# A change to a kernel

A Trainium2 kernel in Tile. Each change is traced through the code before it is run; then its result is given, and at the end why.

## The inputs

From the reference program:

~~~python
D_MODEL = 1024
BATCH = 1
SEQ = 256
DEPTH = 2
D_FF = 2816
A_GROUPS = 4
A_GROUP_DIM = 128
A_WIDTH = A_GROUPS * A_GROUP_DIM
SGU_CHUNK = 128
B_HEADS = 8
HEAD_DIM = 64
B_WIDTH = B_HEADS * HEAD_DIM
MIX_WIDTH = A_WIDTH + B_WIDTH
IN_WIDTH = 2 * A_WIDTH + 3 * B_WIDTH
DILATED_BRANCHES = ((128, 1), (512, 4), (2048, 16))
HALF_STEPS = 64
ATT_BLOCK = 64
ROPE_THETA = 10000.0
POOL_WINDOWS = (2, 4, 8, 16)
POOL_GROUP_DIM = D_MODEL // len(POOL_WINDOWS)
N_EVEN = (DEPTH + 1) // 2
N_ODD = DEPTH // 2
RMS_EPS = 1e-6
NEG_BIG = -1e30
kernel_name = 'hybrid_sgu_dilated_pool_encoder'
_drawn_inputs = setup_inputs
def setup_inputs(seed: int = 0) -> dict:
    key = jax.random.key(seed)
    ks = jax.random.split(key, 20)
    def nrm(k, shape, sc):
        return jax.random.normal(k, shape, jnp.float32) * sc
    def gain(k, shape):
        return 1.0 + 0.02 * jax.random.normal(k, shape, jnp.float32)
    return {
        'x': nrm(ks[0], (BATCH, SEQ, D_MODEL), 1.0),
        'ffn1_norm': gain(ks[1], (DEPTH, D_MODEL)),
        'ffn1_w_gate': nrm(ks[2], (DEPTH, D_MODEL, D_FF), D_MODEL ** -0.5),
        'ffn1_w_up': nrm(ks[3], (DEPTH, D_MODEL, D_FF), D_MODEL ** -0.5),
        'ffn1_w_down': nrm(ks[4], (DEPTH, D_FF, D_MODEL), D_FF ** -0.5),
        'mix_norm': gain(ks[5], (DEPTH, D_MODEL)),
        'even_w_in': nrm(ks[6], (N_EVEN, D_MODEL, IN_WIDTH), D_MODEL ** -0.5),
        'sgu_norm': gain(ks[7], (N_EVEN, A_GROUPS, A_GROUP_DIM)),
        'sgu_w_spatial': nrm(ks[8], (N_EVEN, A_GROUPS, SGU_CHUNK, SGU_CHUNK), SGU_CHUNK ** -0.5),
        'sgu_b_spatial': 1.0 + 0.1 * jax.random.normal(ks[9], (N_EVEN, A_GROUPS, SGU_CHUNK), jnp.float32),
        'attn_q_norm': gain(ks[10], (N_EVEN, HEAD_DIM)),
        'attn_k_norm': gain(ks[11], (N_EVEN, HEAD_DIM)),
        'even_w_out': nrm(ks[12], (N_EVEN, MIX_WIDTH, D_MODEL), MIX_WIDTH ** -0.5),
        'pool_w_group': nrm(ks[13], (N_ODD, len(POOL_WINDOWS), POOL_GROUP_DIM, POOL_GROUP_DIM), POOL_GROUP_DIM ** -0.5),
        'pool_scale': gain(ks[14], (N_ODD, D_MODEL)),
        'ffn2_norm': gain(ks[15], (DEPTH, D_MODEL)),
        'ffn2_w_gate': nrm(ks[16], (DEPTH, D_MODEL, D_FF), D_MODEL ** -0.5),
        'ffn2_w_up': nrm(ks[17], (DEPTH, D_MODEL, D_FF), D_MODEL ** -0.5),
        'ffn2_w_down': nrm(ks[18], (DEPTH, D_FF, D_MODEL), D_FF ** -0.5),
    }
def setup_inputs(seed=0):
    import zlib
    import numpy as np
    out = dict(_drawn_inputs(seed))
    spreads = {}
    factors = {'ffn1_norm': 4.648,
     'mix_norm': 2.925,
     'sgu_norm': 7.097,
     'attn_q_norm': 8.0,
     'attn_k_norm': 8.0,
     'pool_scale': 5.034,
     'ffn2_norm': 6.144}
    for name, (base, spread) in spreads.items():
        noise = np.random.default_rng([zlib.crc32(name.encode()), seed]).standard_normal(out[name].shape)
        drawn = base * np.exp(spread * noise) if base else spread * noise
        out[name] = __import__('jax').numpy.asarray(drawn.astype(out[name].dtype))
    for name, factor in factors.items():
        out[name] = (out[name] * factor).astype(out[name].dtype)
    return out
~~~

## The kernel

This version passes the check below.

~~~python
import math
from contextlib import ExitStack
import concourse.bass as bass
import concourse.tile as tile
from concourse import mybir
from concourse._compat import with_exitstack
F32 = mybir.dt.float32
F32R = mybir.dt.float32r
AF = mybir.ActivationFunctionType
OP = mybir.AluOpType
AX = mybir.AxisListType
P = 128
D = 1024
S = 256
FF = 2816
KD = D // P
KF = FF // P
NT = S // P
HEADS = 8
HD = 64
GROUPS = 4
EPS = 1e-6
BRANCHES = ((128, 1), (512, 4), (2048, 16))
HALF_STEPS = 64
WINDOWS = (2, 4, 8, 16)
CT = 16
STEP = 4
PC = CT // STEP
RAW = 3
NB = 4
WARM = 20
KM = 5
EXTRA_AT = 2 * 33 + 33 + 14 + 1
V_NORM = 0
V_POOL = 48
V_SGU = 56
V_N = 60
class Weights:
    def __init__(self, nc, pools, src, extra, extra_at):
        self.nc = nc
        self.raw_pool, self.w_pool = pools
        self.src = src
        self.n = src.shape[0]
        self.extra, self.extra_at = extra, extra_at
        self.raw, self.parts = {}, {}
        self.dma = self.hi = self.lo = self.pos = 0
        self.tasks, self.after = {}, {}
        self.paused = False
    def load(self, cuts=(0, CT)):
        c = self.dma
        if c >= self.n:
            return
        t = self.raw_pool.tile([P, CT * P], F32, name="raw")
        if c == self.extra_at:
            self.extra_at = None
            self.nc.sync.dma_start(t, self.extra)
            self.extra = t
            return
        for i, j in zip(cuts, cuts[1:]):
            self.nc.sync.dma_start(t[:, i * P:j * P], self.src[c, :, i * P:j * P])
        self.raw[c] = t
        self.dma += 1
    def split_hi(self, cuts=1):
        c, q = divmod(self.hi, PC)
        h = self.w_pool.tile([P, STEP * P], F32R, name="wh")
        self.parts[self.hi] = h, self.w_pool.tile([P, STEP * P], F32R, name="wl")
        raw = self.raw[c][:, q * STEP * P:(q + 1) * STEP * P]
        w = STEP * P // cuts
        for i in range(cuts):
            self.nc.scalar.activation(h[:, i * w:(i + 1) * w], raw[:, i * w:(i + 1) * w], AF.Copy)
        self.hi += 1
    def split_lo(self, cuts=1):
        c, q = divmod(self.lo, PC)
        h, l = self.parts[self.lo]
        raw = self.raw[c][:, q * STEP * P:(q + 1) * STEP * P]
        w = STEP * P // cuts
        for i in range(cuts):
            s = slice(i * w, (i + 1) * w)
            self.nc.vector.tensor_sub(l[:, s], raw[:, s], h[:, s].bitcast(F32))
        self.lo += 1
        if q == PC - 1:
            del self.raw[c]
            self.load()
    def pump(self, n):
        limit = min(self.pos // STEP + NB * PC - 1, self.n * PC)
        for _ in range(n):
            if self.hi < limit and self.hi // PC in self.raw:
                self.split_hi()
            if self.lo < min(self.hi, limit - 1) or self.lo < self.hi == self.n * PC:
                self.split_lo()
    @property
    def step(self):
        return self.pos // STEP
    def at(self, step, *tasks):
        self.tasks.setdefault(step, []).extend(tasks)
    def boundary(self):
        for f in self.tasks.pop(self.step, []):
            f()
        if not self.paused:
            self.pump(2 if self.step % 2 and self.step > 12 else 1)
        for f in self.after.pop(self.step, []):
            f()
    def take(self, n=1):
        if self.pos % STEP == 0:
            self.boundary()
        c, o = divmod(self.pos, STEP)
        assert o + n <= STEP
        while self.lo * STEP < self.pos + n:
            if self.hi == self.lo:
                self.split_hi()
            self.split_lo()
        self.pos += n
        wh, wl = self.parts.pop(c) if o + n == STEP else self.parts[c]
        return wh[:, o * P:(o + n) * P], wl[:, o * P:(o + n) * P]
@with_exitstack
def tile_encoder(ctx: ExitStack, tc: tile.TileContext, x, w, vecs, qk_gain, w_sp, b_sp, rope, mask, pool_op, eye, out):
    nc = tc.nc
    cst = ctx.enter_context(tc.tile_pool(name="cst", bufs=1))
    raw_pool = ctx.enter_context(tc.tile_pool(name="raw_pool", bufs=RAW))
    w_pool = ctx.enter_context(tc.tile_pool(name="w_pool", bufs=NB * PC))
    act = ctx.enter_context(tc.tile_pool(name="act", bufs=1))
    tmp = ctx.enter_context(tc.tile_pool(name="tmp", bufs=2))
    t2k = ctx.enter_context(tc.tile_pool(name="t2k", bufs=8))
    psum_a = ctx.enter_context(tc.tile_pool(name="psum_a", bufs=4, space=bass.MemoryType.PSUM))
    psum_b = ctx.enter_context(tc.tile_pool(name="psum_b", bufs=4, space=bass.MemoryType.PSUM))
    ctx.enter_context(tc.manual_schedule())
    W = Weights(nc, (raw_pool, w_pool), w, pool_op, EXTRA_AT)
    def bank():
        return psum_a.tile([P, 512], F32, name="bank")
    def bank2():
        return psum_b.tile([P, 512], F32, name="bank2")
    def f32(ap):
        return ap.bitcast(F32)
    vec = cst.tile([P, V_N], F32, name="vec")
    X = cst.tile([P, KD, S], F32, name="X")
    nc.sync.dma_start(vec, vecs)
    t0 = raw_pool.tile([P, CT * P], F32, name="raw")
    W.raw[0] = t0
    W.dma = 1
    for i in range(4):
        nc.sync.dma_start(X[:, 2 * i:2 * i + 2], x[:, 2 * i:2 * i + 2])
        nc.sync.dma_start(t0[:, i * 512:(i + 1) * 512], w[0, :, i * 512:(i + 1) * 512])
    W.load((0, 8, 16))
    W.load()
    ident = cst.tile([P, P], F32, name="ident")
    maskn = cst.tile([P, NT, S], F32, name="maskn")
    trig = cst.tile([P, 2, NT, HD], F32, name="trig")
    gain = cst.tile([P, 2, HD], F32, name="gain")
    wsp = cst.tile([P, GROUPS, P], F32, name="wsp")
    bsp = cst.tile([P, GROUPS, P], F32, name="bsp")
    nc.sync.dma_start(ident, eye)
    def mixer_loads():
        nc.sync.dma_start(maskn, mask)
        nc.sync.dma_start(trig, rope)
        nc.sync.dma_start(gain, bass.AP(tensor=qk_gain.tensor, offset=qk_gain.offset, ap=[[0, P], [HD, 2], [1, HD]]))
        nc.sync.dma_start(wsp, w_sp)
        nc.sync.dma_start(bsp, bass.AP(tensor=b_sp.tensor, offset=b_sp.offset, ap=[[0, P], [P, GROUPS], [1, P]]))
    W.at(40, mixer_loads)
    ones = cst.tile([P, 1], F32, name="ones")
    nc.gpsimd.memset(ones, 1.0)
    warm = cst.tile([P, S], F32R, name="warm")
    zero = cst.tile([P, S], F32, name="zero")
    nc.vector.memset(zero, 0.0)
    nc.scalar.activation(warm, zero, AF.Copy)
    ps = bank2()
    for _ in range(WARM):
        nc.tensor.matmul(ps[:, :S], lhsT=warm[:, :P], rhs=warm, start=True, stop=True)
    mhalf = cst.tile([P, 16], F32, name="mhalf")
    nc.gpsimd.memset(mhalf, -0.5)
    tab = cst.tile([P, 2, 2, NT, HD], F32, name="tab")
    def rope_tables():
        h = HD // 2
        for j, f in ((0, -1.0), (1, 8.0)):
            g = gain[:, j, :]
            for t in range(NT):
                for what, dst, src in ((0, slice(0, HD), slice(0, HD)), (1, slice(0, h), slice(h, HD)),
                                       (1, slice(h, HD), slice(0, h))):
                    nc.vector.scalar_tensor_tensor(tab[:, j, what, t, dst], trig[:, what, t, dst], f, g[:, src],
                                                   op0=OP.mult, op1=OP.mult)
    class Norm:
        def __init__(self, index):
            self.g = V_NORM + KD * index
            self.hl = act.tile([P, KD, 2, S], F32R, name="x2")
            self.h, self.l = self.hl[:, :, 0], self.hl[:, :, 1]
            self.acc = tmp.tile([P, S], F32, name="acc")
        def high(self, k):
            nc.scalar.activation(self.h[:, k], X[:, k], AF.Copy, scale=vec[:, self.g + k:self.g + k + 1])
        def low(self, k):
            nc.vector.scalar_tensor_tensor(self.l[:, k], X[:, k], vec[:, self.g + k:self.g + k + 1], f32(self.h[:, k]),
                                           op0=OP.mult, op1=OP.subtract)
        def split(self, k):
            self.high(k)
            self.low(k)
        def square(self, k, eng):
            sq = self.acc if k == 0 else tmp.tile([P, S], F32, name="sq")
            nc.scalar.activation(sq, X[:, k], AF.Square)
            if k:
                eng.tensor_tensor(self.acc, self.acc, sq, op=OP.add)
        def add(self, k, eng=nc.vector):
            self.split(k)
            self.square(k, eng)
        def columns(self):
            ps = bank2()
            for t in range(NT):
                nc.tensor.matmul(ps[:, t:t + 1], lhsT=self.acc[:, t * P:(t + 1) * P], rhs=ones, start=True, stop=True)
            v = tmp.tile([P, NT], F32, name="v")
            nc.vector.tensor_scalar(v, ps[:, :NT], 1.0 / D, EPS, op0=OP.mult, op1=OP.add)
            self.col = rsqrt(v, NT)()
        def rows(self, half=None):
            ps = bank2()
            for t in range(NT):
                nc.tensor.matmul(ps[:, t * P:(t + 1) * P], lhsT=self.col[:, t:t + 1].to_broadcast([P, P]), rhs=ident,
                                 start=True, stop=True)
            self.row = tmp.tile([P, S], F32, name="row")
            nc.scalar.activation(self.row, ps[:, :S], AF.Copy)
            if half:
                self.half = tmp.tile([P, S], F32, name="half")
                nc.scalar.activation(self.half, ps[:, :S], AF.Copy, scale=half)
    def rsqrt(v, n):
        y = tmp.tile([P, n], F32, name="rs_y")
        nc.gpsimd.tensor_tensor(y, v, mhalf[:, :n], op=OP.pow)
        def refine():
            a = tmp.tile([P, n], F32, name="rs_a")
            nc.vector.scalar_tensor_tensor(a, y, -0.5, y, op0=OP.mult, op1=OP.mult)
            nc.vector.tensor_mul(a, a, v)
            r = tmp.tile([P, n], F32, name="rs_r")
            nc.vector.scalar_tensor_tensor(r, a, 1.5, y, op0=OP.add, op1=OP.mult)
            return r
        return refine
    def mm3(ps, wh, wl, xh, xl, first, last):
        nc.tensor.matmul(ps, lhsT=wh, rhs=xh, start=first, stop=False)
        nc.tensor.matmul(ps, lhsT=wh, rhs=xl, start=False, stop=False)
        nc.tensor.matmul(ps, lhsT=wl, rhs=xh, start=False, stop=last)
    def mm2(ps, wh, wl, x2, first, last):
        nc.tensor.matmul(ps, lhsT=wh, rhs=x2.rearrange("p h s -> p (h s)"), start=first, stop=False)
        nc.tensor.matmul(ps[:, :S], lhsT=wl, rhs=x2[:, 0], start=False, stop=last)
    def half(ps):
        c = tmp.tile([P, S], F32, name="c")
        nc.scalar.activation(c, ps[:, S:], AF.Copy)
        return c
    def gather(dst, ps, c, mul):
        nc.vector.tensor_add(dst, ps[:, :S], c)
        nc.vector.tensor_mul(dst, dst, mul)
    def mm3x(ps, xh, xl, wh, wl, first, last):
        nc.tensor.matmul(ps, lhsT=xh, rhs=wh, start=first, stop=False)
        nc.tensor.matmul(ps, lhsT=xh, rhs=wl, start=False, stop=False)
        nc.tensor.matmul(ps, lhsT=xl, rhs=wh, start=False, stop=last)
    def ffn(n, nxt, store=False, first=False):
        y2 = [act.tile([P, KF // 2, 2, S], F32R, name=name) for name in ("ya", "yb")]
        def part(f, i):
            return y2[f // (KF // 2)][:, f % (KF // 2), i]
        s0 = W.step
        s1 = s0 + (8 if first else 5)
        def finish(f, pg, pu, at):
            m = {}
            def gate():
                t = m["t"] = tmp.tile([P, S], F32, name="t")
                gather(t, pg, m["c"], n.row)
                nc.scalar.activation(t, t, AF.Silu)
            def up():
                y = m["y"] = tmp.tile([P, S], F32, name="y")
                gather(y, pu, m["c"], m["t"])
                nc.scalar.activation(part(f, 0), y, AF.Copy)
            def low():
                nc.vector.tensor_sub(part(f, 1), m["y"], f32(part(f, 0)))
            W.at(at, lambda: m.update(c=half(pg)))
            W.after.setdefault(at, []).append(gate)
            W.at(at + 1, lambda: m.update(c=half(pu)))
            W.after.setdefault(at + 1, []).append(up)
            W.at(at + 2, low)
        for f in range(KF):
            pg, pu = bank(), bank2()
            order = [(b, k) for h in range(2) for b in range(2) for k in range(4 * h, 4 * h + 4)]
            blocks = []
            for q in range(PC):
                if f == 0 and q == 2:
                    break
                wh, wl = W.take(STEP)
                for i, (b, k) in enumerate(order[STEP * q:STEP * (q + 1)]):
                    c = slice(i * P, (i + 1) * P)
                    mm2((pg, pu)[b], wh[:, c], wl[:, c], n.hl[:, k], k == 0, k == KD - 1)
            if f == 0:
                last = []
                for q in range(2, PC):
                    wh, wl = W.take(STEP)
                    for i, (b, k) in enumerate(order[STEP * q:STEP * (q + 1)]):
                        c = slice(i * P, (i + 1) * P)
                        args = ((pg, pu)[b], wh[:, c], wl[:, c], n.hl[:, k], k == 0, k == KD - 1)
                        if k == KD - 1:
                            last.append(args)
                        else:
                            mm2(*args)
                for args in last:
                    mm2(*args)
                W.at(s1, n.columns)
                W.at(s1 + 2, lambda: n.rows(0.5))
            finish(f, pg, pu, max(s1 + 3 + f, s0 + 4 * f + 5))
        m = Norm(nxt) if nxt is not None else None
        for d in range(KD):
            ps = bank()
            for k in range(KF):
                wh, wl = W.take()
                mm2(ps, wh, wl, y2[k // (KF // 2)][:, k % (KF // 2)], k == 0, k == KF - 1)
            o = tmp.tile([P, S], F32, name="o")
            gather(o, ps, half(ps), n.half)
            nc.vector.tensor_add(X[:, d], X[:, d], o)
            if m:
                m.add(d)
            if store:
                nc.sync.dma_start(out[:, d], X[:, d])
        return m
    def natural(n):
        ps = [bank() for _ in range(NT)]
        for k in range(KD):
            wh, wl = W.take(4)
            for t in range(NT):
                s = slice(t * P, (t + 1) * P)
                mm3x(ps[t], n.h[:, k, s], n.l[:, k, s], wh, wl, k == 0, k == KD - 1)
        return ps
    def even_mixer(n, nxt):
        arena = act.tile([P, KF * S], F32, name="yb")
        used = [0]
        def keep(*shape):
            size = math.prod(shape)
            a = arena[:, used[0]:used[0] + size]
            used[0] += size
            return a.rearrange("p (a b) -> p a b", a=shape[0]) if len(shape) == 2 else a
        qT, kT = keep(4, S), keep(4, S)
        vv = [keep(512) for _ in range(NT)]
        gv = [keep(512) for _ in range(NT)]
        u = keep(GROUPS, S)
        cat = act.tile([P, 2, KD, S], F32R, name="ya")
        ch, cl = cat[:, 0], cat[:, 1]
        s0 = W.step
        def at(step, *tasks):
            W.at(s0 + step, *tasks)
        def gated(ps, step):
            ss = tmp.tile([P, NT, GROUPS], F32, name="ssg")
            sq, r = {}, {}
            def act_t(t):
                nc.scalar.activation(gv[t], ps[t], AF.Gelu, scale=n.col[:, t:t + 1])
                sq[t] = t2k.tile([P, GROUPS, P], F32, name="t2k")
                nc.scalar.activation(sq[t].rearrange("p g d -> p (g d)"), gv[t], AF.Square)
            def sum_t(t):
                nc.vector.tensor_reduce(ss[:, t, :], sq[t], op=OP.add, axis=AX.X)
            def root():
                v = tmp.tile([P, NT * GROUPS], F32, name="vg")
                nc.vector.tensor_scalar(v, ss.rearrange("p t g -> p (t g)"), 1.0 / P, EPS, op0=OP.mult, op1=OP.add)
                r[0] = rsqrt(v, NT * GROUPS)
            def refine():
                r[0] = r[0]().rearrange("p (t g) -> p t g", t=NT)
            def mul_t(t):
                g3 = gv[t].rearrange("p (g d) -> p g d", g=GROUPS)
                nc.vector.tensor_mul(g3, g3, r[0][:, t, :, None].to_broadcast([P, GROUPS, P]))
            at(step, lambda: act_t(0))
            at(step + 1, lambda: act_t(1), lambda: sum_t(0))
            at(step + 2, lambda: sum_t(1))
            at(step + 3, root)
            at(step + 5, refine, lambda: mul_t(0))
            at(step + 6, lambda: mul_t(1))
        def prepare(ps, j, dst, step):
            ss = tmp.tile([P, NT, HEADS], F32, name="ss")
            z, sq, m, r, pt = {}, {}, {}, {}, {}
            h = HD // 2
            def act_t(t):
                z[t] = t2k.tile([P, HEADS, HD], F32, name="t2k")
                nc.scalar.activation(z[t].rearrange("p h d -> p (h d)"), ps[t], AF.Copy, scale=n.col[:, t:t + 1])
                sq[t] = t2k.tile([P, HEADS, HD], F32, name="t2k")
                nc.scalar.activation(sq[t].rearrange("p h d -> p (h d)"), ps[t], AF.Square, scale=n.col[:, t:t + 1])
            def sum_t(t):
                nc.vector.tensor_reduce(ss[:, t, :], sq[t], op=OP.add, axis=AX.X)
                m[t] = t2k.tile([P, HEADS, HD], F32, name="t2k")
                for a, b in ((slice(0, h), slice(h, HD)), (slice(h, HD), slice(0, h))):
                    nc.gpsimd.tensor_tensor(m[t][:, :, a], z[t][:, :, b],
                                            tab[:, j, 1, t, None, a].to_broadcast([P, HEADS, h]), op=OP.mult)
            def cos_t(t):
                nc.vector.tensor_mul(z[t], z[t], tab[:, j, 0, t, None, :].to_broadcast([P, HEADS, HD]))
            def add_t(t):
                nc.vector.tensor_add(z[t], z[t], m[t])
            def root():
                v = tmp.tile([P, NT * HEADS], F32, name="ssv")
                nc.vector.tensor_scalar(v, ss.rearrange("p t h -> p (t h)"), 1.0, HD * EPS, op0=OP.mult, op1=OP.add)
                r[0] = rsqrt(v, NT * HEADS)
            def refine():
                r[0] = r[0]().rearrange("p (t h) -> p t h", t=NT)
            def mul_t(t):
                nc.vector.tensor_mul(z[t], z[t], r[0][:, t, :, None].to_broadcast([P, HEADS, HD]))
            def turn(t):
                b = bank2()
                for i in range(4):
                    nc.tensor.transpose(b[:, i * P:(i + 1) * P],
                                        z[t][:, 2 * i:2 * i + 2, :].rearrange("p h d -> p (h d)"), ident)
                nc.scalar.activation(dst[:, :, t * P:(t + 1) * P], b.rearrange("p (i s) -> p i s", i=4), AF.Copy)
            at(step, lambda: act_t(0))
            at(step + 1, lambda: act_t(1), lambda: sum_t(0))
            at(step + 2, lambda: sum_t(1))
            at(step + 3, root, lambda: cos_t(0))
            at(step + 4, lambda: add_t(0))
            at(step + 5, lambda: cos_t(1))
            at(step + 6, lambda: add_t(1))
            at(step + 7, refine, lambda: mul_t(0))
            at(step + 8, lambda: mul_t(1))
            at(step + 10, lambda: turn(0), lambda: turn(1))
        def spatial(g, step):
            a = {}
            def mix():
                ps = bank2()
                for t in range(NT):
                    nc.tensor.matmul(ps[:, t * P:(t + 1) * P], lhsT=gv[t][:, g * P:(g + 1) * P], rhs=wsp[:, g, :],
                                     start=True, stop=True)
                m = tmp.tile([P, NT, P], F32, name="t")
                nc.vector.scalar_tensor_tensor(m, ps[:, :S].rearrange("p (t s) -> p t s", t=NT),
                                               vec[:, V_SGU + g:V_SGU + g + 1],
                                               bsp[:, g, None, :].to_broadcast([P, NT, P]), op0=OP.mult, op1=OP.add)
                a[0] = tmp.tile([P, S], F32, name="y")
                nc.vector.tensor_mul(a[0], u[:, g], m.rearrange("p t s -> p (t s)"))
                nc.scalar.activation(ch[:, g], a[0], AF.Copy)
            at(step, mix)
            at(step + 1, lambda: nc.vector.tensor_sub(cl[:, g], a[0], f32(ch[:, g])))
        outs = {}
        def head(h, step):
            b = (h % 2) * HD
            tiles = {}
            def scores():
                st = tmp.tile([P, 3, NT], F32, name="st")
                p = t2k.tile([P, NT, S], F32, name="t2k")
                tiles["p"] = p, st
                ps = bank()
                for t in range(NT):
                    nc.tensor.matmul(ps[:, t * S:(t + 1) * S], lhsT=qT[b:b + HD, h // 2, t * P:(t + 1) * P],
                                     rhs=kT[b:b + HD, h // 2, :], start=True, stop=True)
                for t in range(NT):
                    nc.vector.tensor_tensor_reduce(out=p[:, t], in0=ps[:, t * S:(t + 1) * S], in1=maskn[:, t], scale=1.0,
                                                   scalar=3e38, op0=OP.add, op1=OP.min, accum_out=st[:, 0, t:t + 1])
                    nc.scalar.activation(p[:, t], p[:, t], AF.Exp, scale=-1.0, bias=st[:, 0, t:t + 1],
                                         accum_out=st[:, 1, t:t + 1])
            def scale():
                p, st = tiles["p"]
                nc.vector.reciprocal(st[:, 2], st[:, 1])
                for t in range(NT):
                    nc.vector.tensor_scalar(p[:, t], p[:, t], st[:, 2, t:t + 1], None, op0=OP.mult)
            def turn():
                p, _ = tiles.pop("p")
                pt = tiles["pt"] = t2k.tile([P, NT, S], F32, name="t2k")
                ps = bank()
                for c in range(NT):
                    for t in range(NT):
                        o = c * S + t * P
                        nc.tensor.transpose(ps[:, o:o + P], p[:, t, c * P:(c + 1) * P], ident)
                nc.scalar.activation(pt.rearrange("p c s -> p (c s)"), ps, AF.Copy)
            def output():
                if b == 0:
                    outs[0] = bank()
                ps = outs[0]
                pt = tiles.pop("pt")
                for c in range(NT):
                    nc.tensor.matmul(ps[b:b + HD, :S], lhsT=vv[c][:, h * HD:(h + 1) * HD], rhs=pt[:, c, :],
                                     start=c == 0, stop=c == NT - 1)
                if b:
                    k = GROUPS + h // 2
                    nc.scalar.activation(ch[:, k], ps[:, :S], AF.Copy)
                    nc.vector.tensor_sub(cl[:, k], ps[:, :S], f32(ch[:, k]))
            at(step, scores)
            at(step + 1, scale)
            at(step + 2, turn)
            at(step + 3, output)
        at(8, n.columns)
        at(13, n.rows)
        prepare(natural(n), 1, kT, 9)
        prepare(natural(n), 0, qT, 16)
        gated(natural(n), 24)
        for g in range(GROUPS):
            ps = bank2()
            for k in range(KD):
                wh, wl = W.take()
                mm2(ps, wh, wl, n.hl[:, k], k == 0, k == KD - 1)
            def gate(g=g, ps=ps):
                t = tmp.tile([P, S], F32, name="t")
                gather(t, ps, half(ps), n.row)
                nc.scalar.activation(u[:, g], t, AF.Gelu)
            at(26 + 2 * g, gate)
        for g in range(GROUPS):
            spatial(g, 33 + 2 * g)
        psv = []
        for t in range(NT):
            at(40, lambda t=t: nc.scalar.activation(vv[t], psv[t], AF.Copy, scale=n.col[:, t:t + 1]))
        for h in range(HEADS):
            head(h, 38 + h)
        psv += natural(n)
        m = Norm(nxt)
        W.boundary()
        ps = [bank2() for _ in range(KD // 2)]
        for k in range(KM):
            for d in range(KD):
                wh, wl = W.take()
                o = d % 2 * S
                mm3(ps[d // 2][:, o:o + S], wh, wl, ch[:, k], cl[:, k], k == 0 and o == 0, False)
        W.paused = True
        for i in range(KD // 2):
            for d in (2 * i, 2 * i + 1):
                o = d % 2 * S
                for k in range(KM, KD):
                    wh, wl = W.take()
                    mm3(ps[i][:, o:o + S], wh, wl, ch[:, k], cl[:, k], False, k == KD - 1 and o > 0)
            d = slice(2 * i, 2 * i + 2)
            nc.vector.tensor_add(X[:, d], X[:, d], ps[i].rearrange("p (d s) -> p d s", d=2))
            m.high(2 * i)
            m.high(2 * i + 1)
            W.pump(1)
            m.low(2 * i)
            m.low(2 * i + 1)
            m.square(2 * i, nc.gpsimd)
            m.square(2 * i + 1, nc.gpsimd)
        W.paused = False
        return m
    def odd_mixer(n, nxt):
        hw = act.tile([P, NT, D], F32, name="ya")
        banks = []
        for g in range(4):
            ps = bank()
            wh, wl = W.take(4)
            for t in range(NT):
                for k in range(2):
                    kk, s, c = 2 * g + k, slice(t * P, (t + 1) * P), slice(k * 256, (k + 1) * 256)
                    mm3x(ps[:, t * 256:(t + 1) * 256], n.h[:, kk, s], n.l[:, kk, s], wh[:, c], wl[:, c], k == 0, k == 1)
            if g == 1:
                n.columns()
            banks.append(ps)
        for g in range(4):
            c = slice(g * 256, (g + 1) * 256)
            nc.scalar.activation(hw[:, 0, c], banks[g][:, :256], AF.Copy, scale=n.col[:, 0:1])
            nc.vector.tensor_scalar(hw[:, 1, c], banks[g][:, 256:], n.col[:, 1:2], None, op0=OP.mult)
        m = Norm(nxt)
        op = W.extra.rearrange("p (t g s) -> p t g s", t=NT, g=4)
        first = P - max(WINDOWS) // 2
        for e in range(KD):
            ps = bank2()
            c = slice(e * P, (e + 1) * P)
            nc.tensor.matmul(ps[:, :S], lhsT=hw[:, 0, c], rhs=op[:, 0, e // 2, :], start=True, stop=False)
            nc.tensor.matmul(ps[:, first:S], lhsT=hw[:, 1, c], rhs=op[:, 1, e // 2, first:], start=False, stop=True)
            nc.vector.scalar_tensor_tensor(X[:, e], ps[:, :S], vec[:, V_POOL + e:V_POOL + e + 1], X[:, e],
                                           op0=OP.mult, op1=OP.add)
            m.high(e)
            if e:
                m.low(e - 1)
            m.square(e, nc.gpsimd)
        m.low(KD - 1)
        return m
    n = Norm(0)
    for i in range(4):
        n.split(2 * i)
        W.split_hi(2 if i == 0 else 1)
        n.split(2 * i + 1)
        W.split_lo(2 if i == 0 else 1)
        W.at(i + 1, lambda i=i: n.square(2 * i, nc.gpsimd), lambda i=i: n.square(2 * i + 1, nc.gpsimd))
    n = ffn(n, 1, first=True)
    rope_tables()
    n = even_mixer(n, 2)
    n = ffn(n, 3)
    n = ffn(n, 4)
    n = odd_mixer(n, 5)
    ffn(n, None, store=True)
_OUT = "out_dram"
def _constants():
    import numpy as np
    inv = (np.float32(10000.0) ** (-np.arange(0, HD, 2, dtype=np.float32) / np.float32(HD))).astype(np.float32)
    ang = np.arange(S, dtype=np.float32)[:, None] * inv[None, :]
    ang = np.concatenate([ang, ang], axis=-1)
    sin = np.sin(ang).astype(np.float32)
    sin[:, :HD // 2] *= -1
    rope = np.stack([np.cos(ang).astype(np.float32), sin])
    rope = rope.reshape(2, NT, P, HD).transpose(2, 0, 1, 3)
    i = np.arange(S)
    rel = i[None, :] - i[:, None]
    count = sum(((rel % dil == 0) & (abs(rel) <= HALF_STEPS * dil)).astype(np.int64) for _, dil in BRANCHES)
    mask = np.where(count > 0, -np.log(np.maximum(count, 1)), 1e30).astype(np.float32)
    mask = mask.reshape(NT, P, S).transpose(1, 0, 2)
    pool = np.zeros((4, S, S))
    for g, win in enumerate(WINDOWS):
        lo = win // 2
        start, end = np.clip(i - lo, 0, S), np.clip(i - lo + win, 0, S)
        inside = (i[:, None] >= start[None, :]) & (i[:, None] < end[None, :])
        pool[g] = inside / (end - start)[None, :] - np.eye(S)
    pool = pool.astype(np.float32).reshape(4, NT, P, S).transpose(2, 1, 0, 3).reshape(P, CT * P)
    return rope, mask, pool, np.eye(P, dtype=np.float32)
def kernel(**inputs):
    import numpy as np
    import concourse.bacc as bacc
    from concourse.bass_utils import run_bass_kernel_spmd
    a = {k: np.asarray(v) for k, v in inputs.items()}
    def stationary(m, cols=P):
        k, n = m.shape
        return m.reshape(k // P, P, n // cols, cols).transpose(2, 1, 0, 3)
    def chunks(m):
        return m.reshape(P, -1, CT * P).transpose(1, 0, 2)
    def flat(m):
        return chunks(m.transpose(1, 0, 2, 3).reshape(P, -1))
    rope, mask, pool, eye = _constants()
    def ffn(pre, layer):
        g, u = stationary(a[pre + "_w_gate"][layer]), stationary(a[pre + "_w_up"][layer])
        h = np.stack([g.reshape(KF, P, 2, 4 * P), u.reshape(KF, P, 2, 4 * P)], axis=3)
        yield h.reshape(KF, P, CT * P)
        yield flat(stationary(a[pre + "_w_down"][layer]))
    w_in, w_out = a["even_w_in"][0], a["even_w_out"][0]
    zu, zv, zq, zk, za = (w_in[:, 512 * i:512 * (i + 1)] for i in range(5))
    parts = [*ffn("ffn1", 0)]
    parts += [flat(stationary(z, 512)) for z in (zk, zq, zv)]
    parts += [flat(stationary(zu)), flat(stationary(za, 512))]
    wo = stationary(w_out)
    parts += [chunks(np.concatenate([wo[:, :, :KM].transpose(1, 2, 0, 3).reshape(P, -1),
                                     wo[:, :, KM:].transpose(1, 0, 2, 3).reshape(P, -1)], axis=1))]
    parts += [*ffn("ffn2", 0), *ffn("ffn1", 1)]
    wg = np.stack([stationary(a["pool_w_group"][0, g], 256)[0] for g in range(4)])
    parts += [flat(wg)]
    parts += [*ffn("ffn2", 1)]
    w = np.concatenate(parts)
    assert sum(len(p) for p in parts[:-2]) == EXTRA_AT
    norms = [a[k][i] for k, i in (("ffn1_norm", 0), ("mix_norm", 0), ("ffn2_norm", 0),
                                  ("ffn1_norm", 1), ("mix_norm", 1), ("ffn2_norm", 1))]
    vecs = np.concatenate([np.concatenate(norms).reshape(-1, P), a["pool_scale"][0].reshape(-1, P),
                           a["sgu_norm"][0]]).T
    arrays = {
        "x_in": a["x"][0].T.reshape(KD, P, S).transpose(1, 0, 2),
        "w_in": w,
        "vecs_in": vecs,
        "qk_gain_in": np.concatenate([a["attn_q_norm"], a["attn_k_norm"]]),
        "w_sp_in": a["sgu_w_spatial"][0].transpose(2, 0, 1),
        "b_sp_in": a["sgu_b_spatial"][0],
        "rope_in": rope,
        "mask_in": mask,
        "pool_in": pool,
        "eye_in": eye,
    }
    arrays = {k: np.ascontiguousarray(v) for k, v in arrays.items()}
    nc = bacc.Bacc("TRN2", target_bir_lowering=False, num_devices=1)
    args = [nc.dram_tensor(k, v.shape, F32, kind="ExternalInput").ap() for k, v in arrays.items()]
    args.append(nc.dram_tensor(_OUT, (P, KD, S), F32, kind="ExternalOutput").ap())
    with tile.TileContext(nc) as tc:
        tile_encoder(tc, *args)
    r = run_bass_kernel_spmd(nc, [arrays], core_ids=[0])
    o = np.asarray(r.results[0][_OUT])
    return np.ascontiguousarray(o.transpose(2, 1, 0).reshape(1, S, D))
~~~

## The check

Each version is built for the chip and then run in the instruction-level simulator with its race detector on. The run must end, and the outputs must be finite and agree with the reference within bounds. A version can fail by a data race, a semaphore race, a deadlock, NaN or inf, wrong values, a read of memory that it has not written, or a refusal by the build. The simulator fills memory that was never written with NaN and refuses most reads of bytes that still belong to an earlier tile. Tile gives a tile its slot at its first write; tiles of one tag take their slots in the order in which the code first writes them, while other ready work may be reordered; a deadlock over slots is found when the kernel is built.

## Change 1, to the kernel above

~~~diff
--- before.py
+++ after.py
@@ -44,7 +44,7 @@
         self.extra, self.extra_at = extra, extra_at
         self.raw, self.parts = {}, {}
         self.dma = self.hi = self.lo = self.pos = 0
-        self.tasks, self.after = {}, {}
+        self.tasks, self.later = {}, {}
         self.paused = False
     def load(self, cuts=(0, CT)):
         c = self.dma
@@ -93,12 +93,14 @@
         return self.pos // STEP
     def at(self, step, *tasks):
         self.tasks.setdefault(step, []).extend(tasks)
+    def after(self, step, *tasks):
+        self.later.setdefault(step, []).extend(tasks)
     def boundary(self):
         for f in self.tasks.pop(self.step, []):
             f()
         if not self.paused:
             self.pump(2 if self.step % 2 and self.step > 12 else 1)
-        for f in self.after.pop(self.step, []):
+        for f in self.later.pop(self.step, []):
             f()
     def take(self, n=1):
         if self.pos % STEP == 0:
@@ -231,16 +233,23 @@
         nc.tensor.matmul(ps, lhsT=wh, rhs=xh, start=first, stop=False)
         nc.tensor.matmul(ps, lhsT=wh, rhs=xl, start=False, stop=False)
         nc.tensor.matmul(ps, lhsT=wl, rhs=xh, start=False, stop=last)
-    def mm2(ps, wh, wl, x2, first, last):
+    def mm2(ps, wh, wl, x2, first, last, wide=True):
+        if not wide:
+            return mm3(ps[:, :S], wh, wl, x2[:, 0], x2[:, 1], first, last)
         nc.tensor.matmul(ps, lhsT=wh, rhs=x2.rearrange("p h s -> p (h s)"), start=first, stop=False)
         nc.tensor.matmul(ps[:, :S], lhsT=wl, rhs=x2[:, 0], start=False, stop=last)
-    def half(ps):
+    def other(ps, wide=True):
+        if not wide:
+            return None
         c = tmp.tile([P, S], F32, name="c")
         nc.scalar.activation(c, ps[:, S:], AF.Copy)
         return c
     def gather(dst, ps, c, mul):
-        nc.vector.tensor_add(dst, ps[:, :S], c)
-        nc.vector.tensor_mul(dst, dst, mul)
+        if c is None:
+            nc.vector.tensor_mul(dst, ps[:, :S], mul)
+        else:
+            nc.vector.tensor_add(dst, ps[:, :S], c)
+            nc.vector.tensor_mul(dst, dst, mul)
     def mm3x(ps, xh, xl, wh, wl, first, last):
         nc.tensor.matmul(ps, lhsT=xh, rhs=wh, start=first, stop=False)
         nc.tensor.matmul(ps, lhsT=xh, rhs=wl, start=False, stop=False)
@@ -263,46 +272,40 @@
                 nc.scalar.activation(part(f, 0), y, AF.Copy)
             def low():
                 nc.vector.tensor_sub(part(f, 1), m["y"], f32(part(f, 0)))
-            W.at(at, lambda: m.update(c=half(pg)))
-            W.after.setdefault(at, []).append(gate)
-            W.at(at + 1, lambda: m.update(c=half(pu)))
-            W.after.setdefault(at + 1, []).append(up)
+            W.at(at, lambda: m.update(c=other(pg, wide)))
+            W.after(at, gate)
+            W.at(at + 1, lambda: m.update(c=other(pu, wide)))
+            W.after(at + 1, up)
             W.at(at + 2, low)
+        wide = not first
         for f in range(KF):
             pg, pu = bank(), bank2()
-            order = [(b, k) for h in range(2) for b in range(2) for k in range(4 * h, 4 * h + 4)]
-            blocks = []
+            late = []
             for q in range(PC):
-                if f == 0 and q == 2:
-                    break
                 wh, wl = W.take(STEP)
-                for i, (b, k) in enumerate(order[STEP * q:STEP * (q + 1)]):
+                for i in range(STEP):
+                    k = q // 2 * STEP + i
                     c = slice(i * P, (i + 1) * P)
-                    mm2((pg, pu)[b], wh[:, c], wl[:, c], n.hl[:, k], k == 0, k == KD - 1)
+                    args = ((pg, pu)[q % 2], wh[:, c], wl[:, c], n.hl[:, k], k == 0, k == KD - 1, wide)
+                    if f == 0 and k == KD - 1:
+                        late.append(args)
+                    else:
+                        mm2(*args)
+            for args in late:
+                mm2(*args)
             if f == 0:
-                last = []
-                for q in range(2, PC):
-                    wh, wl = W.take(STEP)
-                    for i, (b, k) in enumerate(order[STEP * q:STEP * (q + 1)]):
-                        c = slice(i * P, (i + 1) * P)
-                        args = ((pg, pu)[b], wh[:, c], wl[:, c], n.hl[:, k], k == 0, k == KD - 1)
-                        if k == KD - 1:
-                            last.append(args)
-                        else:
-                            mm2(*args)
-                for args in last:
-                    mm2(*args)
                 W.at(s1, n.columns)
                 W.at(s1 + 2, lambda: n.rows(0.5))
             finish(f, pg, pu, max(s1 + 3 + f, s0 + 4 * f + 5))
         m = Norm(nxt) if nxt is not None else None
         for d in range(KD):
+            short = store and d == KD - 1
             ps = bank()
             for k in range(KF):
                 wh, wl = W.take()
-                mm2(ps, wh, wl, y2[k // (KF // 2)][:, k % (KF // 2)], k == 0, k == KF - 1)
+                mm2(ps, wh, wl, y2[k // (KF // 2)][:, k % (KF // 2)], k == 0, k == KF - 1, not short)
             o = tmp.tile([P, S], F32, name="o")
-            gather(o, ps, half(ps), n.half)
+            gather(o, ps, other(ps, not short), n.half)
             nc.vector.tensor_add(X[:, d], X[:, d], o)
             if m:
                 m.add(d)
@@ -476,7 +479,7 @@
                 mm2(ps, wh, wl, n.hl[:, k], k == 0, k == KD - 1)
             def gate(g=g, ps=ps):
                 t = tmp.tile([P, S], F32, name="t")
-                gather(t, ps, half(ps), n.row)
+                gather(t, ps, other(ps), n.row)
                 nc.scalar.activation(u[:, g], t, AF.Gelu)
             at(26 + 2 * g, gate)
         for g in range(GROUPS):
~~~

### Trace

1. Hunks in order.
 - `__init__`: the dict attribute `after` becomes `later`; no memory is touched.
 - `Weights.after` becomes a method that appends to `self.later`, and `boundary` pops `self.later`.
 - `mm2` gains `wide=True`; when it is false it calls `mm3` on `ps[:, :S]`. It touches the banks of tags `bank` and `bank2`.
 - `half` is renamed `other(ps, wide)` and may return None without writing a tile of tag `c`.
 - `gather` gets a branch for `c is None`.
 - `finish` uses the new names and the free variable `wide`.
 - The gate/up loop is merged for all f: a computed `k`, and a list `late`.
 - The down loop sets `short` for the final d of the storing ffn.
 - The even mixer's `gate` calls `other(ps)`.

2. Names. Does an instance attribute still hide the method `after`? `self.tasks, self.later = {}, {}` no longer creates one, so `W.after(at, gate)` reaches the method. Both uses in `finish` were rewritten, and no other `W.after` is printed. Calls of the old `half(` stood in `finish` (two), the down loop and the mixer `gate`; all four now read `other(`. `Norm.rows(self, half=None)` has its own parameter, and `self.half` is an attribute, so neither needs the removed function. `finish` reads `wide`, which is assigned before the f loop calls `finish`, so the closure cell is filled.

3. Callback order. Old code did `setdefault(at, []).append(gate)`; the new method does `setdefault(step, []).extend(tasks)` with one task. For the first ffn s0=0 and s1=8, so `at` = max(11+f, 4f+5): 11, 12, 13, then 17 for f=3. At step 12 the tasks are `other(pu0)` and `other(pg1)`, and the later list is up0, gate1. up0 reads `m["t"]` written by gate0 at step 11. The registration sequence is the same, so tag `t` with two slots is first written in the same sequence: gate0, gate1, with up0 reading t0 before gate2 at 13 needs its slot.

4. Merged loop indices. The old `order` listed h=0: (b0,k0-3), (b1,k0-3), then h=1: (b0,k4-7), (b1,k4-7). New: q=0 gives b=0, k=0..3; q=1 gives b=1, k=0..3; q=2 gives b=0, k=4..7; q=3 gives b=1, k=4..7. These match, including the column slice `i*P`. The host stacks g half then u half per 4·P columns, which is the same b alternation. For f=0, k=7 appears at q=2 i=3 and q=3 i=3; both go to `late` and run after the loop, pg first and then pu. For f=1 and f=21 `late` stays empty.

5. Late reads of weights. The pg entry of `late` holds `wh` of part 2 while the step-3 boundary pumps more splits. Can its slot be taken? `limit` is pos//STEP + 15, at step 3 equal to 18, so the greatest part index written is at most 17, which needs at most the 17-16 = 1st part's slot. Part 2 is safe. The late read also comes earlier in the code than the boundary of step 4, since the `late` loop runs before f=1's first `take`.

6. Narrow accumulation. With `wide` false, `mm3(ps[:, :S], wh, wl, x2[:, 0], x2[:, 1], first, last)` runs. x2 is `n.hl[:, k]`, shape [P,2,S], so index 0 is the high part and index 1 the low part, each [128,256], matching the 256 output columns. Values: wh·xh + wh·xl + wl·xh, which equals the old left half (wh·xh + wl·xh) plus the old right half (wh·xl). k=0 sets start on the first of its three matmuls only; the next ones accumulate. The PSUM page of the Trainium skill says a start matmul clears the written bits over the whole 2 KiB bank and sets them on the columns it writes; columns 0..255 are set, and all 23 later matmuls (8·3−1) hit just those. pg and pu come from separate pools, one bank each, so the interleaving pg k0-3, pu k0-3, pg k4-7 never clears the partner's bits. For f=0 the delayed k=7 entries carry stop and are last in each bank.

7. Does anything read columns 256..511 of a narrow bank? `other` returns None before it touches `ps[:, S:]`. `gather` with None executes `tensor_mul(dst, ps[:, :S], mul)`. In the first ffn both `other` calls in `finish` receive the `wide` that `mm2` received, so writer and reader agree for each f. In the down loop both take `not short`. The first ffn's down loop has store False, so it is wide for all d: 512 columns are written and `other` reads 256..511. The mixer uses the default True on both sides. No unwritten half is read.

8. Operand legality and sources. `tensor_mul(dst, ps[:, :S], mul)`: one PSUM input and one SBUF input, output [128,256] fp32 in SBUF; the rule of at most one PSUM tensor input for VectorE holds. `mul` is `n.row` in gate: written by `rows` at step 10, first read by gate0 at 11. For up, mul is `m["t"]`, after Silu in step 11. In the short case it is `n.half`, produced since ffn registers `n.rows(0.5)`. The `dst` tile `t` is now first written by this multiply, in full, before Silu reads it in place. The F32R operands and the [P,256] moving shape are what `mm3` takes in the output projection.

9. Slots. Does the removed ScalarE copy or the longer PE stream upset the PSUM rotation? `bank`: pg0, pg1, pg2 are open by step 8 and pg3 first appears at step 12, after gate0 (step 11) has read pg0; four slots hold this. `bank2`: the warm tile, pu0, pu1, the columns tile at step 8, pu2 at 8, rows at 10, pu3 at 12. Up0 at 12 depends on rows at 10. The rows tile can take the slot of the columns tile, whose only reader is the `v` computation at step 8. The number and sequence of first writes in both tags are unchanged, and pg0 loses a reader, so each release comes no later in code. Tag `c` gets fewer tiles: each of its remaining tiles is read by the very next `gather` or by one in the same boundary. At step 12 of a non-first ffn two `c` tiles are live in two slots, as up and gate read one each; that list is as it was.

10. Bank conflicts. pg is read by VectorE in gate while PE writes other banks. The multiply follows the last matmul of pg as a data dependence inside one tile, which Tile's tracking orders with a semaphore. The reuse of the slot at pg4 waits for that multiply. The ScalarE reader is gone with its own wait, and nothing else leaned on it, since the VectorE read of `ps[:, :S]` is itself a recorded access.

11. Last column block. With store and d=7, k=0..21 gives 66 matmuls on a bank from `bank()` with earlier wide contents. Start at k=0 overwrites 0..255, stop comes at k=21 on the third matmul, then the multiply by `n.half`, the add into X[:,7] and the store. Step 6 covers the sum. Part of `y2` for k=11..21 comes from `yb` at index k%11, as before.

12. Weighing. Every renamed name resolves, the merged order equals the old one, and the narrow groups write exactly what is read. The riskiest new access is the VectorE read of a half-written bank in `gather`; `nc.vector.tensor_mul(dst, ps[:, :S], mul)` together with `if not wide: return None` closes it. The remaining doubt is slot release in the builder, where first-write sequences are unaltered. The forecast is that the version passes.

Verdict before the run: it passes the check (chance of passing: 96 in 100).

### Result

The version passed the check.

## Why change 1 passed

A near version read memory that it had not written, or went out of bounds:

~~~text
RuntimeError: Attempt to read data for psum tensor bank_1832 (id: 46) accessed memory that's uninitialized
~~~

From that version to this one:

~~~diff
--- before.py
+++ after.py
@@ -300,11 +300,11 @@
         m = Norm(nxt) if nxt is not None else None
         for d in range(KD):
-            wide = not (store and d == KD - 1)
+            short = store and d == KD - 1
             ps = bank()
             for k in range(KF):
                 wh, wl = W.take()
-                mm2(ps, wh, wl, y2[k // (KF // 2)][:, k % (KF // 2)], k == 0, k == KF - 1, wide)
+                mm2(ps, wh, wl, y2[k // (KF // 2)][:, k % (KF // 2)], k == 0, k == KF - 1, not short)
             o = tmp.tile([P, S], F32, name="o")
-            gather(o, ps, other(ps, wide), n.half)
+            gather(o, ps, other(ps, not short), n.half)
             nc.vector.tensor_add(X[:, d], X[:, d], o)
             if m:
~~~

The fragile place is the late reading of `wide` inside `finish`. The callbacks `lambda: m.update(c=other(pg, wide))` and `lambda: m.update(c=other(pu, wide))` look `wide` up when they run, not when they are registered. In the first ffn, f=21 registers them at max(32, 89) = 89 and at 90. The down loop starts at step 88, so both run inside it.

Here `wide = not first` is the only assignment in `ffn`, and the down loop uses a separate `short`. The callbacks therefore still see False, `other` returns None, and `gather` reads only `ps[:, :S]`, which `mm3` wrote.

The near version assigned `wide = not (store and d == KD - 1)` in the down loop. With store False, this makes `wide` True before step 88. At 89, `other(pg, wide)` would then copy `ps[:, S:]`, columns 256 to 511, of a bank filled only in 0 to 255. The message names a psum tensor `bank_1832` with uninitialized data. That fits tag `bank` and likely pg of f=21; the message names no instruction. The deciding rule comes from the code (a Python closure reads the variable's current value) and from the check's refusal of unwritten reads, which the message shows.

On a chip. No chip run of this version is shown, and a pass in the simulator leaves that open.

The trace in hindsight. The forecast was right. Step 7 decided it by pairing narrow writers with narrow readers, and step 2 saw that `wide` is a closure variable. Neither asked whether `wide` changes before the callbacks at 89 and 90, so the main risk was closed only by half.

Step 9 is false in three places. "pu2 at 8": its first write follows q=1's `take`, at step 9. "pu3 at 12": 13. "At step 12 of a non-first ffn two `c` tiles": pu0's and pg1's callbacks meet at s0+9, and f=2's callbacks start at s0+13.

The pass settles the slot doubt of step 12 for the build. No step rested on left-out lines.

To carry over. When deferred lambdas use a mode variable of the enclosing function, list every later assignment to that name and compare it with the step at which the last callback runs, here the f=21 callbacks inside the down loop.
